# A change to a kernel

A Trainium2 kernel in raw Bass. Each change is traced through the code before it is run; then its result is given, and at the end why.

## The inputs

From the reference program:

~~~python
D_MODEL = 1024
BATCH = 1
SEQ = 256
DEPTH = 1
DEC_BATCH = 8
DEC_SEQ = 1
PAST_LEN = 2048
PAGE_SIZE = 128
GLA_HEADS = 4
GLA_KEY_WIDTH = D_MODEL // 2
GLA_VAL_WIDTH = D_MODEL
GLA_DK = GLA_KEY_WIDTH // GLA_HEADS
GLA_DV = GLA_VAL_WIDTH // GLA_HEADS
GLA_GATE_RANK = 16
GLA_GATE_TAU = 16.0
GLA_CHUNK = 64
RG_WIDTH = D_MODEL
RG_BLOCKS = 8
RG_BLOCK_W = RG_WIDTH // RG_BLOCKS
CONV_W = 4
RG_C = 8.0
N_BRANCH = 2
N_IN = 2 * GLA_KEY_WIDTH + 2 * GLA_VAL_WIDTH + GLA_GATE_RANK + RG_WIDTH + N_BRANCH * D_MODEL
N_EXPERTS = 32
TOP_K = 4
D_EXPERT = D_MODEL
SWIGLU_LIMIT = 7.0
SWIGLU_ALPHA = 1.702
MOE_BLOCK = 128
DEEPNORM_ALPHA = (2.0 * DEPTH) ** 0.25
DEEPNORM_BETA = (8.0 * DEPTH) ** -0.25
LN_EPS = 1e-5
kernel_name = 'gla_rglru_moe_deepnorm_step'
~~~

The reference program's inputs, by name, type and shape:

~~~text
x_prompt: float32 [1, 256, 1024]
x_sample: float32 [8, 1, 1024]
state_gla: float32 [1, 8, 4, 128, 256]
state_rglru: float32 [1, 8, 1024]
state_conv: float32 [1, 8, 3, 1024]
ln1_g: float32 [1, 1024]
ln1_b: float32 [1, 1024]
w_in: float32 [1, 1024, 6160]
gla_w_a2: float32 [1, 16, 512]
gla_b_a: float32 [1, 512]
gla_norm_g: float32 [1, 1024]
rg_conv_w: float32 [1, 4, 1024]
rg_conv_b: float32 [1, 1024]
rg_w_a: float32 [1, 8, 128, 128]
rg_b_a: float32 [1, 1024]
rg_w_x: float32 [1, 8, 128, 128]
rg_b_x: float32 [1, 1024]
rg_lambda: float32 [1, 1024]
b_merge: float32 [1, 2048]
w_branch: float32 [1, 2, 1024, 1024]
w_o: float32 [1, 1024, 1024]
ln2_g: float32 [1, 1024]
ln2_b: float32 [1, 1024]
router_w: float32 [1, 1024, 32]
router_b: float32 [1, 32]
moe_w_gu: float32 [1, 32, 1024, 2048]
moe_b_gu: float32 [1, 32, 2048]
moe_w_down: float32 [1, 32, 1024, 1024]
moe_b_down: float32 [1, 32, 1024]
~~~

## The kernel

This version passes the check below. Parts that the changes do not touch are left out, as marked.

~~~python
from contextlib import ExitStack
import concourse.bass as bass
from concourse import mybir
F32 = mybir.dt.float32
BF16 = mybir.dt.bfloat16
I32 = mybir.dt.int32
ALU = mybir.AluOpType
ACT = mybir.ActivationFunctionType
AX_X = mybir.AxisListType.X
P = 128
D = 1024
NB = D // P
SEQ, DEC = 256, 8
T = SEQ + DEC
H, DK, DV = 4, 128, 256
CH = 64
NCH = SEQ // CH
RANK = 16
CW = 4
CIN = CW - 1 + SEQ + DEC * CW
COUT = CIN - (CW - 1)
E = 32
CAP = 64
PAIRS = E // 2
PASSES = -(-T // CAP)
F = D
ALPHA = 2.0 ** 0.25
EPS = 1e-5
LIMIT, SWISH = 7.0, 1.702
TILES = [(0, P), (P, P), (2 * P, DEC)]
NT = len(TILES)
FAR = 4096.0
WCOL = 256
SLOT = NB * T
PACK = {}
# ... lines 36 to 41 left out
NPACK = _at
OUT_CONVP, OUT_CONVS, OUT_HP, OUT_HS = 0, 24, 24 + 192, 24 + 192 + 8
NOUT = OUT_HS + NB * DEC
# ... lines 45 to 58 left out
def build(nc, xT, w_in, w_branch, w_o, gla_w_a2, rg_w_a, rg_w_x, state_gla, pack, b_gu, ln1_g, ln1_b, ln2_g, ln2_b,
# ... lines 60 to 67 left out
    def add_tiles(name, matrix, col, blocks):
        for b in range(0, blocks, 2):
            tiles.append((name, b, matrix, col + b * P))
    add_tiles("xr", w_in[0], xr0, NB)
# ... lines 72 to 76 left out
    add_tiles("b1", w_branch[0, 1], 0, NB)
    add_tiles("b0", w_branch[0, 0], 0, NB)
    add_tiles("wo", w_o[0], 0, NB)
    tile_of = {f"{n}{b + j}": (i, j) for i, (n, b, _, _) in enumerate(tiles) for j in range(2)}
    with ExitStack() as ctx:
        def sb(name, shape, dt=F32):
            return ctx.enter_context(nc.sbuf_tensor(name, shape, dt))
        def ps(name, shape):
            return ctx.enter_context(nc.psum_tensor(name, shape, F32))
        def sem(name):
            return ctx.enter_context(nc.semaphore(name))
        gu_w = sb("gu_w", [P, NB, 2 * F])
        dn_w = sb("dn_w", [P, NB, D])
        ring = dn_w[:, :, :].rearrange("p (s a) n -> p s (a n)", a=2).rearrange("p s (k n) -> p s k n", n=WCOL)
        gate_w = gu_w[:, 7, :].rearrange("p (w n d) -> p w n d", w=2, n=NB)
        dstate = [gu_w[:, 5 + i // 2, (i % 2) * D:(i % 2 + 1) * D] for i in range(4)]
        x_in = sb("x_in", [P, NB, T])
        arena = sb("arena", [P, 10 * SLOT])
        def slot(i, first=0, size=SLOT):
            return arena[:, i * SLOT + first:i * SLOT + first + size]
        def blocks(ap, n):
            return ap.rearrange("p (n t) -> p n t", n=n)
        HALF = H * T
        cin = blocks(slot(0, 0, NB * CIN), NB)
        xc = blocks(slot(2), NB)
        rgate = blocks(slot(3), NB)
        igate = blocks(slot(4), NB)
        decay = blocks(slot(5), NB)
        root = blocks(slot(6), NB)
        ctmp = slot(6, 0, 2 * COUT).rearrange("p (a n) -> p a n", a=2)
# ... lines 107 to 135 left out
        HF = F // 2
# ... lines 137 to 147 left out
        b3 = slot(1, 1024, F).bitcast(BF16)[0:3 * E, :]
        braw = gu_w[0:3 * E, 4, :]
        y2 = slot(0, 0, NT * D).rearrange("p (t n) -> p t n", t=NT)
        consts = sb("consts", [P, NPACK])
        def con(name):
            a, w = PACK[name]
            return consts[:, a:a + w]
# ... lines 155 to 157 left out
        before = sb("before", [P, P])
# ... lines 159 to 162 left out
        low_w = sb("low_w", [P, NB, RANK])
# ... lines 164 to 194 left out
        NRX = (PASSES + 1) * E
# ... lines 196 to 205 left out
        GATE, UP, DOWN, ACTT = (pool4[:, i, :] for i in range(4))
        GATH, SCAT, SCAT2 = ub, ob, ub
        last_bank = [ub[:, 0, :], ub[:, 1, :], ob[:, 1, :], pool4[:, 2, :], pool4[:, 3, :], ob[:, 0, :]]
        tile_in = [sem(f"tile_in{i}") for i in range(4)]
        filled = [sem(f"filled{i}") for i in range(4)]
        drained = [sem(f"drained{i}") for i in range(4)]
        x_landed, pack_in, low_in, a2_in, gate_in = (sem(n) for n in ("x_landed", "pack_in", "low_in", "a2_in", "gate_in"))
        ln_in, ln2_in, rb_in, bdn_in = (sem(n) for n in ("ln_in", "ln2_in", "rb_in", "bdn_in"))
        dst_in = [sem(f"dst_in{i}") for i in range(4)]
        dst_out = [sem(f"dst_out{i}") for i in range(4)]
# ... lines 216 to 232 left out
        braw_in, b3_step, oh_ready = sem("braw_in"), sem("b3_step"), sem("oh_ready")
# ... lines 234 to 245 left out
        def bank(name):
            return pool4[:, job[name] % 4, :]
        def open_job(eng, name):
            i = job[name]
            if i >= 4:
                eng.wait_ge(drained[i % 4], i // 4)
        def wait_filled(eng, name):
            eng.wait_ge(filled[job[name] % 4], job[name] // 4 + 1)
        def wait_drained(eng, name):
            eng.wait_ge(drained[job[name] % 4], job[name] // 4 + 1)
        fl = lambda name: filled[job[name] % 4]
        dr = lambda name: drained[job[name] % 4]
        class Steps:
            def __init__(self, eng, s):
                self.eng, self.s, self.n, self.base = eng, s, 0, 0
            def done(self, ins):
                ins.then_inc(self.s, 1)
                self.n += 1
            def settle(self):
                self.eng.wait_ge(self.s, self.base + self.n)
        def moe_loops(eng, body):
            with eng.Fori(0, PAIRS) as pair:
                body(pair, pair)
            eng.wait_ge(flag_done, 1)
            over = eng.value_load(flag[0:1, 0:1], min_val=0, max_val=1)
            with eng.If(over == 1):
                with eng.Fori(1, PASSES) as turn:
                    with eng.Fori(0, PAIRS) as pair:
                        body(turn * PAIRS + pair, pair)
        block = ctx.enter_context(nc.Block())
        @block.sync
        def _(sp):
            sp.dma_start(x_in[:, :, :], xT).then_inc(x_landed, 16)
            for i, (name, b, matrix, col) in enumerate(tiles):
                if i >= 4:
                    former = tiles[i - 4]
                    wait_filled(sp, f"{former[0]}{former[1] + 1}")
                sp.dma_start(ring[:, i % 4, :, :],
                             matrix[:, col:col + WCOL].rearrange("(k p) n -> p k n", p=P)).then_inc(tile_in[i % 4], 16)
                if i == 0:
                    sp.dma_start(consts[:, :], pack).then_inc(pack_in, 16)
                    sp.dma_start(low_w[:, :, :], w_in[0, :, low0:low0 + RANK].rearrange("(k p) n -> p k n", p=P)
                                 ).then_inc(low_in, 16)
                    sp.dma_start(a2[:, :], gla_w_a2[0]).then_inc(a2_in, 16)
                if i == 2:
                    for part in range(3):
                        sp.dma_start(braw[part * E:(part + 1) * E, :], b_gu[0]).then_inc(braw_in, 16)
                if i == 1:
                    sp.dma_start(gate_w[:, 0, :, :], rg_w_a[0].rearrange("n c d -> c n d")).then_inc(gate_in, 16)
                    sp.dma_start(gate_w[:, 1, :, :], rg_w_x[0].rearrange("n c d -> c n d")).then_inc(gate_in, 16)
            sp.wait_ge(b3_step, 9)
            for i in range(4):
                sp.wait_ge(dst_out[i], 32)
            def body(it, pair):
                for j in range(2):
                    n = it * 2 + j
                    for k in range(NB):
                        sp.wait_ge(gu_used, n * NB + k + 1)
                        sp.dma_start(gu_w[:, k, :], w_gu[0, bass.ds(pair * 2 + j, 1), k * P:(k + 1) * P, :]
                                     .rearrange("e p n -> (e p) n")).then_inc(gu_in[k], 16)
                    for k in range(NB):
                        sp.wait_ge(dn_used, n * NB + k + 1)
                        sp.dma_start(dn_w[:, k, :], w_down[0, bass.ds(pair * 2 + j, 1), k * P:(k + 1) * P, :]
                                     .rearrange("e p n -> (e p) n")).then_inc(dn_in[k], 16)
            moe_loops(sp, body)
            for t, (first, rows) in enumerate(TILES):
                sp.wait_ge(y2_done, t + 1)
                dst = y_prompt[0, first:first + rows, :] if t < 2 else y_sample.rearrange("b s d -> (b s) d")
                sp.dma_start(dst, y2[0:rows, t, :]).then_inc(stored, 16)
            sp.wait_ge(stored, 16 * NT)
        @block.gpsimd
        def _(pool):
# ... lines 318 to 336 left out
            for part in range(3):
                pool.wait_ge(pool_c, 10 + part)
                g.iota(which[part * E:(part + 1) * E, :], pattern=[[0, CAP]], base=0, channel_multiplier=1,
                       allow_small_or_imprecise_dtypes=True).then_inc(pool_c, 1)
            pool.wait_ge(pool_c, 13)
            g.iota(eid[:, 0:E], pattern=[[1, E]], base=0, channel_multiplier=0,
                   allow_small_or_imprecise_dtypes=True).then_inc(pool_c, 1)
            pool.wait_ge(pool_c, 14)
            g.memset(eid[:, E:E + 1], 0.0).then_inc(pool_c, 1)
            pool.wait_ge(braw_in, 48)
            n = 0
            for part in range(3):
                r = slice(part * E, (part + 1) * E)
                if n:
                    pool.wait_ge(b3_step, n)
                for _ in range(part):
                    g.tensor_copy(b3[r, :], braw[r, :]).then_inc(b3_step, 1)
                    pool.wait_ge(b3_step, n + 1)
                    g.tensor_tensor(braw[r, :], braw[r, :], b3[r, :], ALU.subtract).then_inc(b3_step, 1)
                    n += 2
                    pool.wait_ge(b3_step, n)
                g.tensor_copy(b3[r, :], braw[r, :]).then_inc(b3_step, 1)
                n += 1
            pool.wait_ge(b3_step, n)
            pool.wait_ge(pool_c, 15)
            for b in range(DEC):
                i = b % 4
                if b >= 4:
                    pool.wait_ge(d_done, b - 3)
                    pool.wait_ge(od_full, b - 3)
                    pool.dma_start(gla_sample[0, b - 4].rearrange("h p v -> p h v"),
                                   dstate[i].rearrange("p (h v) -> p h v", h=H)).then_inc(dst_out[i], 16)
                    pool.wait_ge(dst_out[i], 16)
                pool.dma_start(dstate[i].rearrange("p (h v) -> p h v", h=H),
                               state_gla[0, b].rearrange("h p v -> p h v")).then_inc(dst_in[i], 16)
                if b == 3:
                    pool.dma_start(rb[:, :], router_b.partition_broadcast(P).rearrange("p a e -> p (a e)")).then_inc(rb_in, 16)
            for b in range(4, DEC):
                pool.wait_ge(d_done, b + 1)
                pool.wait_ge(od_full, b + 1)
                pool.dma_start(gla_sample[0, b].rearrange("h p v -> p h v"),
# ... lines 378 to 401 left out
            for i, t in enumerate((2, 0, 1)):
                rows = TILES[t][1]
                y = rest[t][0:rows, :]
                if t == 2:
                    pool.wait_ge(xp_hi, 2)
                    g.tensor_tensor(y, x1[0:rows, t, :], xparts[t][0][0:rows, :], ALU.subtract).then_inc(xp_r1_small, 1)
                else:
                    pool.wait_ge(xp_r2, i)
                pool.wait_ge(xp_mid, i + 1)
                g.tensor_tensor(y, y, xparts[t][1][0:rows, :], ALU.subtract).then_inc(xp_r2, 1)
            for i in range(4):
                pool.wait_ge(dst_out[i], 32)
        @block.tensor
        def _(pe):
            mm = nc.tensor.matmul
            def project(name, rhs):
                i, half = tile_of[name]
                pe.wait_ge(tile_in[i % 4], 16 * (i // 4 + 1))
                open_job(pe, name)
                for k in range(NB):
                    last = mm(bank(name)[:, 0:T], ring[:, i % 4, k, half * P:(half + 1) * P], rhs[:, k, :],
                              start=(k == 0), stop=(k == NB - 1))
                last.then_inc(fl(name), 1)
            def turn(name, pieces):
                open_job(pe, name)
                for out, in_ in pieces:
                    rows = in_.shape[0]
                    last = nc.tensor.transpose(out, in_, ident[0:rows, 0:rows])
                last.then_inc(fl(name), 1)
            pe.wait_ge(x_landed, 16)
            for n in range(NB):
                project(f"xr{n}", x_in)
            open_job(pe, "low")
            pe.wait_ge(low_in, 16)
            for k in range(NB):
                last = mm(bank("low")[0:RANK, 0:T], low_w[:, k, :], x_in[:, k, :], start=(k == 0), stop=(k == NB - 1))
            last.then_inc(fl("low"), 1)
            for n in range(H):
                project(f"k{n}", x_in)
            pe.wait_ge(gate_in, 32)
            for n in range(NB):
                pe.wait_ge(conv_done, n + 1)
                for w, name in enumerate((f"r{n}", f"i{n}")):
                    open_job(pe, name)
                    mm(bank(name)[:, 0:T], gate_w[:, w, n, :], xc[:, n, :], start=True, stop=True).then_inc(fl(name), 1)
            for n in range(H):
                project(f"q{n}", x_in)
            for n in range(NB):
                project(f"v{n}", x_in)
            wait_drained(pe, "low")
            pe.wait_ge(a2_in, 16)
            for h in range(H):
                open_job(pe, f"z{h}")
                mm(bank(f"z{h}")[:, 0:T], a2[:, h * DK:(h + 1) * DK], lowT[:, :], start=True, stop=True
                   ).then_inc(fl(f"z{h}"), 1)
            for n in range(NB):
                project(f"g{n}", x_in)
            pe.wait_ge(pool_c, 10)
            for n in range(NB):
                wait_drained(pe, f"v{n}")
# ... lines 462 to 471 left out
            for c in range(NCH):
                p0, cols = (c % 2) * CH, slice(c * CH, (c + 1) * CH)
                for h in range(H):
                    g = 2 * h + c // 2
                    last = mm(bank("sc")[p0:p0 + CH, g * CH:(g + 1) * CH], ke[:, h, cols], qe[:, h, cols],
                              start=True, stop=True)
            last.then_inc(fl("sc"), 1)
            def chunk(c):
                t, p0, cols = c // 2, (c % 2) * CH, slice(c * CH, (c + 1) * CH)
                rows = slice(p0, p0 + CH)
                if c == 2:
                    pe.wait_ge(o_read, 1)
                for h in range(H):
                    out = ob[rows, h // 2, (h % 2) * DV:(h % 2 + 1) * DV]
                    if c:
                        pe.wait_ge(s_done, (c - 1) * H + h + 1)
                    last = mm(out, scs[rows, 2 * h + t, :], vtok[rows, t, h * DV:(h + 1) * DV],
                              start=True, stop=(c == 0))
                    if c:
                        last = mm(out, qe[:, h, cols], Sg[:, h, :], start=False, stop=True)
                last.then_inc(o_full, 1)
                for h in range(H):
                    if c and h % 2 == 0:
                        pe.wait_ge(s_done, (c - 1) * H + h + 2)
                    last = mm(ub[:, h // 2, (h % 2) * DV:(h % 2 + 1) * DV], kdt[rows, t, h * DK:(h + 1) * DK],
                              vtok[rows, t, h * DV:(h + 1) * DV], start=True, stop=True)
                    if h % 2:
                        last.then_inc(u_full, 1)
            for name in [f"vt{t}{s}" for t in range(NT) for s in range(2)] + [f"kt{t}" for t in range(NT)] + ["sc"]:
                wait_drained(pe, name)
            for c in range(NCH):
                chunk(c)
                project(f"m{2 * c}", x_in)
                project(f"m{2 * c + 1}", x_in)
            pe.wait_ge(o_read, 2)
            for b in range(DEC):
                pe.wait_ge(km_done, b + 1)
# ... lines 509 to 512 left out
                    last = mm(ub[:, h // 2, (h % 2) * DV:(h % 2 + 1) * DV], km[:, b % 2, h * DK:(h + 1) * DK],
                              vtok[0:DEC, 2, h * DV:(h + 1) * DV], start=True, stop=True)
                last.then_inc(d_full, 1)
                project(f"m{NB + b}", x_in)
                pe.wait_ge(d_done, b + 1)
                for n in range(NB):
                    h, col = n // 2, (n % 2) * P
# ... lines 520 to 556 left out
            def logits(k):
                wait_drained(pe, f"xt{k}")
                return mm(ob[0:E, 0, 0:T], router_w[:, k, :], x1T[:, k, :], start=(k == 0), stop=(k == NB - 1))
# ... lines 560 to 580 left out
            def gather():
                for n in range(NB):
                    for t in range(NT):
                        for part in range(3):
                            last = mm(GATH[:, n // 4, n % 4 * P:(n % 4 + 1) * P], xparts[t][part][:, n * P:(n + 1) * P],
                                      pick[:, t, :], start=(t == 0 and part == 0), stop=(t == NT - 1 and part == 2))
                last.then_inc(gath_done, 1)
            def turn_weights(done):
                for t, (first, rows) in enumerate(TILES):
                    last = nc.tensor.transpose(SCAT[:, 0, first:first + rows], wpick[0:rows, t, :],
                                               ident[0:rows, 0:rows])
                last.then_inc(done, 1)
# ... lines 593 to 597 left out
            def body(it, pair):
                for j in range(2):
                    n = it * 2 + j
                    if j == 0:
                        pe.wait_ge(xg_ready, it + 1)
                    pe.wait_ge(gu_read, n + 1)
                    pe.wait_ge(oh_ready, n + 1)
                    quarters = [((GATE, UP)[f // 2][f % 2 * CAP:(f % 2 + 1) * CAP, :], slice(f * HF, (f + 1) * HF))
                                for f in range(4)]
                    for out, cols in quarters:
                        mm(out, oh[:, :], b3[:, cols], start=True, stop=False)
                    for k in range(NB):
                        pe.wait_ge(gu_in[k], n * 16 + 16)
                        for out, cols in quarters:
                            last = mm(out, xg[:, k, j * CAP:(j + 1) * CAP], gu_w[:, k, cols],
                                      start=False, stop=(k == NB - 1))
                        last.then_inc(gu_used, 1)
                    if j == 0:
                        pe.wait_ge(wpicked, it + 1)
                        pe.wait_ge(scat_read, it * 5 + 1)
                        turn_weights(scat_done)
                        pe.wait_ge(eo_ready, n + 1)
                        for d in range(4):
                            pe.wait_ge(scat_read, it * 5 + 2 + max(d - 1, 0))
                            for x in range(2):
                                last = mm((SCAT, SCAT2)[d % 2][:, x, 0:T], eo[:, (2 * d + x) * P:(2 * d + x + 1) * P],
                                          swT, start=True, stop=True)
                            last.then_inc(scat_done, 1)
                    else:
                        pe.wait_ge(picked, it + 2)
                        pe.wait_ge(scat_read, it * 5 + 6)
                        gather()
                    pe.wait_ge(act_ready, n + 1)
                    for c in range(4):
                        last = nc.tensor.transpose(ACTT[:, c * P:(c + 1) * P], act_s[:, c * P:(c + 1) * P], ident[:, :])
                    last.then_inc(act_tr, 1)
                    pe.wait_ge(actt_ready, n + 1)
                    pe.wait_ge(eo_ready, n + 1)
                    for k in range(NB):
                        pe.wait_ge(dn_in[k], n * 16 + 16)
                        for s in range(2):
                            last = mm(DOWN[s * CAP:(s + 1) * CAP, :], act_t[:, k % 4, k // 4 * CAP:(k // 4 + 1) * CAP],
                                      dn_w[:, k, s * HF:(s + 1) * HF], start=(k == 0), stop=(k == NB - 1))
                        last.then_inc(dn_used, 1)
# ... lines 642 to 661 left out
        def _(sc):
            me = Steps(sc, act)
            a = nc.scalar.activation
            sc.wait_ge(pack_in, 16)
            me.done(a(sp_[:, 0, :], con("lam"), ACT.Abs))
            me.settle()
            me.done(a(sp_[:, 0, :], sp_[:, 0, :], ACT.Exp, scale=-1.0))
            me.settle()
            a(sp_[:, 1, :], sp_[:, 0, :], ACT.Ln, bias=1.0).then_inc(z_ln, 1)
            for n in range(NB):
                wait_filled(sc, f"xr{n}")
                nc.scalar.copy(cin[:, n, CW - 1:CW - 1 + SEQ], bank(f"xr{n}")[:, 0:SEQ])
                nc.scalar.copy(cin[:, n, 2 * (CW - 1) + SEQ:CIN:CW], bank(f"xr{n}")[:, SEQ:T]).then_inc(dr(f"xr{n}"), 1)
            wait_filled(sc, "low")
            nc.scalar.copy(lowT[:, :], bank("low")[0:RANK, 0:T]).then_inc(dr("low"), 1)
            for h in range(H):
                wait_filled(sc, f"k{h}")
                nc.scalar.copy(kT[:, h, :], bank(f"k{h}")[:, 0:T]).then_inc(dr(f"k{h}"), 1)
            for n in range(NB):
                for name, dst, bias in ((f"r{n}", rgate, "b_r"), (f"i{n}", igate, "b_i")):
                    wait_filled(sc, name)
                    a(dst[:, n, :], bank(name)[:, 0:T], ACT.Sigmoid, bias=con(bias)[:, n:n + 1]).then_inc(dr(name), 1)
            for h in range(H):
                wait_filled(sc, f"q{h}")
                nc.scalar.mul(qT[:, h, :], bank(f"q{h}")[:, 0:T], DK ** -0.5).then_inc(dr(f"q{h}"), 1)
            sc.wait_ge(z_min, 1)
            for n in range(NB):
                wait_drained(sc, f"r{n}")
            for n in range(NB):
# ... lines 691 to 693 left out
            for n in range(4):
                wait_filled(sc, f"v{n}")
                nc.scalar.copy(vT[:, n, :], bank(f"v{n}")[:, 0:T]).then_inc(dr(f"v{n}"), 1)
            sc.wait_ge(rg_root, 1)
            a(root, root, ACT.Sqrt).then_inc(rg_rooted, 1)
            for n in range(4, NB):
                wait_filled(sc, f"v{n}")
                nc.scalar.copy(vT[:, n, :], bank(f"v{n}")[:, 0:T]).then_inc(dr(f"v{n}"), 1)
            sc.wait_ge(rg_done, 2)
            for h in range(H):
                wait_filled(sc, f"z{h}")
                a(zb[:, h, :], bank(f"z{h}")[:, 0:T], ACT.Abs, bias=con("b_a")[:, h:h + 1]).then_inc(z_abs, 1)
# ... lines 706 to 714 left out
            for n in range(NB):
                wait_filled(sc, f"g{n}")
                a(gT[:, n, :], bank(f"g{n}")[:, 0:T], ACT.Sigmoid).then_inc(gsig, 1)
            for t, (first, rows) in enumerate(TILES):
                for s in range(2):
                    name = f"vt{t}{s}"
                    wait_filled(sc, name)
                    nc.scalar.copy(vtok[0:rows, t, s * 512:(s + 1) * 512], bank(name)[0:rows, :]).then_inc(dr(name), 1)
            def merge_gate(n):
                wait_filled(sc, f"m{n}")
                dst = mgla[:, n, :] if n < NB else mrg[:, n - NB, :]
                a(dst, bank(f"m{n}")[:, 0:T], ACT.Sigmoid, bias=con("b_merge")[:, n:n + 1]).then_inc(dr(f"m{n}"), 1)
            sc.wait_ge(gla_in, 5)
            for name in ("kt0", "kt1", "kt2"):
                wait_filled(sc, name)
            for c in range(NCH):
                if c % 2 == 1:
                    sc.wait_ge(o_full, c + 1)
                    nc.scalar.copy(otok[:, c // 2, :], ob[:, :, :].rearrange("p a n -> p (a n)")).then_inc(o_read, 1)
                merge_gate(2 * c)
                merge_gate(2 * c + 1)
            for b in range(DEC):
                merge_gate(NB + b)
            sc.wait_ge(od_full, DEC)
            nc.scalar.copy(odT[:, :, :].rearrange("p n b -> p (n b)"), ob[:, 0, 0:NB * DEC]).then_inc(od_sb, 1)
            sc.wait_ge(o_var, 1)
            a(rs[:, 0, 0:2 * H], rs[:, 0, 0:2 * H], ACT.Sqrt).then_inc(o_std, 1)
            for s in range(2):
                wait_filled(sc, f"od{s}")
                nc.scalar.copy(otok[0:DEC, 2, s * 512:(s + 1) * 512], bank(f"od{s}")[0:DEC, :]).then_inc(dr(f"od{s}"), 1)
            sc.wait_ge(o_var, 2)
            a(rs[0:DEC, 0, 2 * H:3 * H], rs[0:DEC, 0, 2 * H:3 * H], ACT.Sqrt).then_inc(o_std, 1)
# ... lines 747 to 755 left out
            def x1_hi(t):
                rows = TILES[t][1]
                if t == 2:
                    sc.wait_ge(x1_small, 2)
                    sc.wait_ge(xp_zero, 3)
                else:
                    sc.wait_ge(x1_done, t + 1)
                nc.scalar.copy(xparts[t][0][0:rows, :], x1[0:rows, t, :]).then_inc(xp_hi, 1)
            def x1_mid(t):
                rows = TILES[t][1]
                if t == 2:
                    sc.wait_ge(xp_r1_small, 1)
                else:
                    sc.wait_ge(xp_r1, t + 1)
                nc.scalar.copy(xparts[t][1][0:rows, :], rest[t][0:rows, :]).then_inc(xp_mid, 1)
# ... lines 771 to 791 left out
            def body(it, pair):
                for j in range(2):
                    n = it * 2 + j
                    sc.wait_ge(gclip, n + 1)
                    a(sbuf_, gbuf, ACT.Sigmoid, scale=SWISH).then_inc(sig_done, 1)
                    sc.wait_ge(act_tr, n + 1)
                    nc.scalar.copy(act_t, ACTT.rearrange("p (c s) -> p c s", c=4)).then_inc(actt_ready, 1)
                    if j == 1:
                        sc.wait_ge(gath_done, it + 2)
                        nc.scalar.copy(xg, GATH[:, :, :].rearrange("p a n -> p (a n)").rearrange("p (n c) -> p n c", n=NB)
                                       ).then_inc(xg_ready, 1)
                    sc.wait_ge(dn_used, n * NB + 2 * NB)
                    sc.wait_ge(scat_done, it * 5 + 5)
                    for s in range(2):
                        last = nc.scalar.copy(eo[j * CAP:(j + 1) * CAP, s * HF:(s + 1) * HF],
                                              DOWN[s * CAP:(s + 1) * CAP, :])
                    last.then_inc(eo_ready, 1)
            moe_loops(sc, body)
            nc.scalar.copy(rs[0:1, 0, 1:2], ident[0:1, 0:1]).then_inc(eo_last, 1)
            for t, (first, rows) in enumerate(TILES):
                sc.wait_ge(y2_var, t + 1)
                a(rs1[0:rows, 0, t:t + 1], rs1[0:rows, 0, t:t + 1], ACT.Sqrt).then_inc(y2_std, 1)
        @block.vector
        def _(v):
            me = Steps(v, dve)
            V = nc.vector
            stt, tt, ts = V.scalar_tensor_tensor, V.tensor_tensor, V.tensor_scalar
            me.done(V.memset(cin[:, :, 0:CW - 1], 0.0))
            v.wait_ge(pack_in, 16)
            me.done(V.tensor_copy(cin[:, :, CW - 1 + SEQ:CIN].rearrange("p n (b f) -> p n b f", f=CW)[:, :, :, 0:CW - 1],
                                  con("conv0").rearrange("p (n b f) -> p n b f", n=NB, b=DEC)))
# ... lines 823 to 830 left out
            for n in range(NB):
                wait_drained(v, f"xr{n}")
                w = lambda j: conv_w[:, n, j:j + 1]
                tmp = ctmp[:, 0, :]
# ... lines 835 to 920 left out
            def k_row(b):
                ts(km[:, b % 2, :], kdt[0:DEC, 2, :], ident[0:DEC, b:b + 1], None, ALU.mult).then_inc(km_done, 1)
# ... lines 923 to 964 left out
            def normalise(t):
                rows = TILES[t][1]
                for h in range(H):
                    o = otok[0:rows, t, h * DV:(h + 1) * DV]
                    last = ts(o, o, mv[0:rows, t, h, 0:1], rs[0:rows, 1, t * H + h:t * H + h + 1], ALU.subtract, ALU.mult)
                last.then_inc(o_norm, 1)
# ... lines 971 to 991 left out
            for n in range(NB):
                wait_drained(v, f"m{n}")
                wait_drained(v, f"b1{n}")
            for n in range(NB):
                wait_filled(v, f"b0{n}")
                me.done(tt(mgla[:, n, :], bank(f"b0{n}")[:, 0:T], mgla[:, n, :], ALU.mult))
                me.settle()
                tt(merged[:, n, :], merged[:, n, :], mgla[:, n, :], ALU.add).then_inc(dr(f"b0{n}"), 1)
            v.wait_ge(x_landed, 16)
            for n in range(NB):
                wait_filled(v, f"wo{n}")
                stt(yT[:, n, :], x_in[:, n, :], ALPHA, bank(f"wo{n}")[:, 0:T], ALU.mult, ALU.add).then_inc(dr(f"wo{n}"), 1)
                if n in (1, 3):
                    V.memset(xparts[2][n // 2], 0.0).then_inc(xp_zero, 1)
# ... lines 1006 to 1067 left out
            v.wait_ge(sel_done, 4)
            tt(ex[:, :, :], lg[:, :, :], mx[:, :, 0:1].to_broadcast([P, NT, E]), ALU.subtract).then_inc(lg_done, 1)
            me.done(ts(eq[:, :, :], sel[:, :, :], -FAR, FAR, ALU.mult, ALU.add))
            me.settle()
# ... lines 1072 to 1076 left out
            def choose(first):
                tt(pick.rearrange("p t (j c) -> p t j c", j=2), iota4,
                   rankx[:, :, first].unsqueeze(3).to_broadcast([P, NT, 2, CAP]), ALU.is_equal).then_inc(picked, 1)
# ... lines 1080 to 1083 left out
            v.wait_ge(pool_c, 15)
            def one_hot(first):
                ts(oh[:, :], which[:, :], eid[:, first], None, ALU.is_equal).then_inc(oh_ready, 1)
            v.wait_ge(b3_step, 9)
            one_hot(slice(0, 1))
            v.wait_ge(ex_done, 1)
            me.done(tt(ex[:, :, :], ex[:, :, :], sel[:, :, :], ALU.mult))
# ... lines 1091 to 1106 left out
            def body(it, pair):
                me.n, me.base = 0, it * STEP + base
                for j in range(2):
                    n = it * 2 + j
                    e = pair * 2 + j
                    v.wait_ge(gu_used, n * NB + 2 * NB)
                    ts(gbuf, GATE, LIMIT, None, ALU.min).then_inc(gclip, 1)
                    ts(ubuf, UP, LIMIT, -LIMIT, ALU.min, ALU.max).then_inc(gu_read, 1)
                    one_hot(bass.ds(e + 1, 1))
                    if j == 0:
                        v.wait_ge(scat_done, it * 5 + 1)
                        V.tensor_copy(swT, SCAT[:, 0, 0:T]).then_inc(scat_read, 1)
                    v.wait_ge(gclip, n + 1)
                    v.wait_ge(gu_read, n + 2)
                    me.done(stt(tbuf, ubuf, 1.0, gbuf, ALU.add, ALU.mult))
                    me.settle()
                    v.wait_ge(sig_done, n + 1)
                    tt(act_s, tbuf, sbuf_, ALU.mult).then_inc(act_ready, 1)
                    if j == 0:
                        v.wait_ge(scat_read, it * 5 + 2)
                        for d in range(4):
                            v.wait_ge(scat_done, it * 5 + 2 + d)
                            y = yacc[:, 2 * d:2 * d + 2, :]
                            tt(y, y, (SCAT, SCAT2)[d % 2][:, :, 0:T], ALU.add).then_inc(scat_read, 1)
                        tt(wpick.rearrange("p t (j c) -> p t j c", j=2), pick.rearrange("p t (j c) -> p t j c", j=2),
                           wtx[:, :, bass.ds(pair * 2, 2)].unsqueeze(3).to_broadcast([P, NT, 2, CAP]), ALU.mult
                           ).then_inc(wpicked, 1)
                        v.wait_ge(wpicked, it + 2)
                        v.wait_ge(gath_done, it + 1)
                        choose(bass.ds(it * 2 + 2, 2))
                assert me.n == STEP, me.n
            STEP = 2
# ... lines 1139 to 1158 left out
            def finish(t):
                rows = TILES[t][1]
                y = y2[0:rows, t, :]
                me.done(stt(y, y, mv1[0:rows, t, 0:1], ln2[0:rows, 0, :], ALU.subtract, ALU.mult))
                v.wait_ge(y2_std, t + 1)
                me.done(V.reciprocal(rs1[0:rows, 1, t:t + 1], rs1[0:rows, 0, t:t + 1]))
                me.settle()
                stt(y, y, rs1[0:rows, 1, t:t + 1], ln2[0:rows, 1, :], ALU.mult, ALU.add).then_inc(y2_done, 1)
# ... lines 1167 to 1181 left out
_NAMES = ("xT", "w_in", "w_branch", "w_o", "gla_w_a2", "rg_w_a", "rg_w_x", "state_gla", "pack", "moe_b_gu", "ln1_g", "ln1_b",
          "ln2_g", "ln2_b", "router_b", "moe_w_gu", "moe_w_down", "moe_b_down")
_OUTS = (("y_prompt", (1, SEQ, D)), ("y_sample", (DEC, 1, D)), ("gla_prompt", (1, 1, H, DK, DV)),
         ("gla_sample", (1, DEC, H, DK, DV)), ("small", (P, NOUT)))
def kernel(**inputs):
# ... lines 1187 to 1190 left out
    def channels(a):
        a = np.moveaxis(a, -1, 0)
        a = a.reshape((-1, P) + a.shape[1:])
        return np.moveaxis(a, 1, 0)
# ... lines 1195 to 1208 left out
    for name in _NAMES:
        a = np.ascontiguousarray(x[name])
        arrays[f"in_{name}"] = a
        args.append(nc.dram_tensor(f"in_{name}", a.shape, mybir.dt.from_np(a.dtype), kind="ExternalInput").ap())
    for name, shape in _OUTS:
        args.append(nc.dram_tensor(f"out_{name}", shape, F32, kind="ExternalOutput").ap())
# ... lines 1215 to 1217 left out
    def rows(a, inner):
        a = a.reshape((P, NB) + inner)
        return np.moveaxis(a, (1, 0), (-2, -1)).reshape(inner + (D,))
# ... lines 1221 to 1227 left out
~~~

## The check

Each version is built for the chip and then run in the instruction-level simulator with its race detector on. The run must end, and the outputs must be finite and agree with the reference within bounds. A version can fail by a data race, a semaphore race, a deadlock, NaN or inf, wrong values, a read of memory that it has not written, or a refusal by the build. The simulator fills memory that was never written with NaN and refuses most reads of bytes that still belong to an earlier tile. The race detector takes semaphore waits and drains, with what follows from them, as order. Queue order serves between TensorE's matmuls and transposes, except in the row-tile case below; on another engine it does not order a compute instruction's write after an earlier compute instruction's read, whatever the distance. It also counts as data races, when nothing orders them, two engines on one PSUM bank and 32-partition quadrant, reads included; two matmuls from different row tiles of one tiling mode into one bank and quadrant; and two Pool instructions in which different Q7 cores both read or both write the same 16 partitions, the cores being counted from each operand's start partition. A wait on an engine's compute instruction covers its earlier compute instructions. Most reads of SBUF or PSUM bytes last written under another tensor's name are refused, padding included.

## Change 1, to the kernel above

~~~diff
--- before.py
+++ after.py
@@ -3,6 +3,7 @@
 from concourse import mybir
 F32 = mybir.dt.float32
 BF16 = mybir.dt.bfloat16
+F32R = mybir.dt.float32r
 I32 = mybir.dt.int32
 ALU = mybir.AluOpType
 ACT = mybir.ActivationFunctionType
@@ -20,6 +21,7 @@
 CIN = CW - 1 + SEQ + DEC * CW
 COUT = CIN - (CW - 1)
 E = 32
+SPLITS = 3
 CAP = 64
 PAIRS = E // 2
 PASSES = -(-T // CAP)
@@ -78,6 +80,9 @@
     add_tiles("b0", w_branch[0, 0], 0, NB)
     add_tiles("wo", w_o[0], 0, NB)
     tile_of = {f"{n}{b + j}": (i, j) for i, (n, b, _, _) in enumerate(tiles) for j in range(2)}
+    split_jobs = [f"{n}{b}" for n, m in (("xr", NB), ("k", H), ("q", H), ("v", NB), ("g", NB), ("m", 2 * NB)) for b in range(m)]
+    NSPLIT = len(split_jobs)
+    split_of = {n: p for p, n in enumerate(split_jobs)}
     with ExitStack() as ctx:
         def sb(name, shape, dt=F32):
             return ctx.enter_context(nc.sbuf_tensor(name, shape, dt))
@@ -85,12 +90,20 @@
             return ctx.enter_context(nc.psum_tensor(name, shape, F32))
         def sem(name):
             return ctx.enter_context(nc.semaphore(name))
+        gu_at = -(-nc.sbuf_base // 32) * 32
         gu_w = sb("gu_w", [P, NB, 2 * F])
         dn_w = sb("dn_w", [P, NB, D])
         ring = dn_w[:, :, :].rearrange("p (s a) n -> p s (a n)", a=2).rearrange("p s (k n) -> p s k n", n=WCOL)
         gate_w = gu_w[:, 7, :].rearrange("p (w n d) -> p w n d", w=2, n=NB)
         dstate = [gu_w[:, 5 + i // 2, (i % 2) * D:(i % 2 + 1) * D] for i in range(4)]
         x_in = sb("x_in", [P, NB, T])
+        WB = NB * P
+        xh = nc.alloc_sbuf_tensor_at("xh", [P, NB, T], F32R, offset=gu_at + 4 * (NB * 2 * F + NB * D))
+        wh = [nc.alloc_sbuf_tensor_at(f"wh{i}", [P, NB, P], F32R, offset=gu_at + 8 * i * WB) for i in range(SPLITS)]
+        wl = [nc.alloc_sbuf_tensor_at(f"wl{i}", [P, NB, P], F32R, offset=gu_at + 8 * i * WB + 4 * WB) for i in range(SPLITS)]
+        xl_most = nc.alloc_sbuf_tensor_at("xl_most", [P, NB - 1, T], F32R, offset=gu_at + 8 * SPLITS * WB)
+        xl_rest = sb("xl_rest", [P, T], F32R)
+        xl = [xl_most[:, k, :] for k in range(NB - 1)] + [xl_rest[:, :]]
         arena = sb("arena", [P, 10 * SLOT])
         def slot(i, first=0, size=SLOT):
             return arena[:, i * SLOT + first:i * SLOT + first + size]
@@ -100,6 +113,7 @@
         cin = blocks(slot(0, 0, NB * CIN), NB)
         xc = blocks(slot(2), NB)
         rgate = blocks(slot(3), NB)
+        x_raw = blocks(slot(4), NB)
         igate = blocks(slot(4), NB)
         decay = blocks(slot(5), NB)
         root = blocks(slot(6), NB)
@@ -209,6 +223,8 @@
         tile_in = [sem(f"tile_in{i}") for i in range(4)]
         filled = [sem(f"filled{i}") for i in range(4)]
         drained = [sem(f"drained{i}") for i in range(4)]
+        x_hi, x_lo, w_hi, w_lo_first, w_lo = (sem(n) for n in ("x_hi", "x_lo", "w_hi", "w_lo_first", "w_lo"))
+        x_again = sem("x_again")
         x_landed, pack_in, low_in, a2_in, gate_in = (sem(n) for n in ("x_landed", "pack_in", "low_in", "a2_in", "gate_in"))
         ln_in, ln2_in, rb_in, bdn_in = (sem(n) for n in ("ln_in", "ln2_in", "rb_in", "bdn_in"))
         dst_in = [sem(f"dst_in{i}") for i in range(4)]
@@ -255,6 +271,12 @@
             eng.wait_ge(drained[job[name] % 4], job[name] // 4 + 1)
         fl = lambda name: filled[job[name] % 4]
         dr = lambda name: drained[job[name] % 4]
+        def raw_block(p):
+            i, half = tile_of[split_jobs[p]]
+            return ring[:, i % 4, :, half * P:(half + 1) * P]
+        def wait_raw(eng, p):
+            i = tile_of[split_jobs[p]][0]
+            eng.wait_ge(tile_in[i % 4], 16 * (i // 4 + 1))
         class Steps:
             def __init__(self, eng, s):
                 self.eng, self.s, self.n, self.base = eng, s, 0, 0
@@ -275,7 +297,7 @@
         block = ctx.enter_context(nc.Block())
         @block.sync
         def _(sp):
-            sp.dma_start(x_in[:, :, :], xT).then_inc(x_landed, 16)
+            sp.dma_start(x_raw, xT).then_inc(x_landed, 16)
             for i, (name, b, matrix, col) in enumerate(tiles):
                 if i >= 4:
                     former = tiles[i - 4]
@@ -287,13 +309,16 @@
                     sp.dma_start(low_w[:, :, :], w_in[0, :, low0:low0 + RANK].rearrange("(k p) n -> p k n", p=P)
                                  ).then_inc(low_in, 16)
                     sp.dma_start(a2[:, :], gla_w_a2[0]).then_inc(a2_in, 16)
+                if name == "b1" and b == NB - 2:
+                    wait_filled(sp, f"m{2 * NB - 1}")
+                    sp.dma_start(x_in[:, :, :], xT).then_inc(x_again, 16)
                 if i == 2:
                     for part in range(3):
                         sp.dma_start(braw[part * E:(part + 1) * E, :], b_gu[0]).then_inc(braw_in, 16)
                 if i == 1:
                     sp.dma_start(gate_w[:, 0, :, :], rg_w_a[0].rearrange("n c d -> c n d")).then_inc(gate_in, 16)
                     sp.dma_start(gate_w[:, 1, :, :], rg_w_x[0].rearrange("n c d -> c n d")).then_inc(gate_in, 16)
-            sp.wait_ge(b3_step, 9)
+            sp.wait_ge(b3_step, 5)
             for i in range(4):
                 sp.wait_ge(dst_out[i], 32)
             def body(it, pair):
@@ -343,22 +368,32 @@
                    allow_small_or_imprecise_dtypes=True).then_inc(pool_c, 1)
             pool.wait_ge(pool_c, 14)
             g.memset(eid[:, E:E + 1], 0.0).then_inc(pool_c, 1)
+            def low_part(p):
+                pool.wait_ge(w_hi, p + 1)
+                if p > 2:
+                    pool.wait_ge(w_lo, p - 2)
+                g.tensor_tensor(wl[p % SPLITS][:, :, :], raw_block(p), wh[p % SPLITS][:, :, :], ALU.subtract
+                                ).then_inc(w_lo, 1)
+            BIASED = 15
+            for p in range(2, BIASED):
+                low_part(p)
+            pool.wait_ge(w_lo, BIASED - 2)
             pool.wait_ge(braw_in, 48)
-            n = 0
-            for part in range(3):
-                r = slice(part * E, (part + 1) * E)
-                if n:
-                    pool.wait_ge(b3_step, n)
-                for _ in range(part):
-                    g.tensor_copy(b3[r, :], braw[r, :]).then_inc(b3_step, 1)
-                    pool.wait_ge(b3_step, n + 1)
+            def bias_part(part):
+                r = slice(part * E, 3 * E)
+                if part:
                     g.tensor_tensor(braw[r, :], braw[r, :], b3[r, :], ALU.subtract).then_inc(b3_step, 1)
-                    n += 2
-                    pool.wait_ge(b3_step, n)
+                    pool.wait_ge(b3_step, 2 * part)
                 g.tensor_copy(b3[r, :], braw[r, :]).then_inc(b3_step, 1)
-                n += 1
-            pool.wait_ge(b3_step, n)
+                pool.wait_ge(b3_step, 2 * part + 1)
             pool.wait_ge(pool_c, 15)
+            bias_part(0)
+            for p in range(BIASED, NSPLIT - NB - 4):
+                low_part(p)
+                if p == NSPLIT - 2 * NB + 2:
+                    pool.wait_ge(w_lo, p - 1)
+                    bias_part(1)
+                    bias_part(2)
             for b in range(DEC):
                 i = b % 4
                 if b >= 4:
@@ -366,11 +401,14 @@
                     pool.wait_ge(od_full, b - 3)
                     pool.dma_start(gla_sample[0, b - 4].rearrange("h p v -> p h v"),
                                    dstate[i].rearrange("p (h v) -> p h v", h=H)).then_inc(dst_out[i], 16)
+                    low_part(NSPLIT - NB + b)
                     pool.wait_ge(dst_out[i], 16)
                 pool.dma_start(dstate[i].rearrange("p (h v) -> p h v", h=H),
                                state_gla[0, b].rearrange("h p v -> p h v")).then_inc(dst_in[i], 16)
                 if b == 3:
                     pool.dma_start(rb[:, :], router_b.partition_broadcast(P).rearrange("p a e -> p (a e)")).then_inc(rb_in, 16)
+                    for p in range(NSPLIT - NB - 4, NSPLIT - NB + 4):
+                        low_part(p)
             for b in range(4, DEC):
                 pool.wait_ge(d_done, b + 1)
                 pool.wait_ge(od_full, b + 1)
@@ -422,22 +460,35 @@
                     last = mm(bank(name)[:, 0:T], ring[:, i % 4, k, half * P:(half + 1) * P], rhs[:, k, :],
                               start=(k == 0), stop=(k == NB - 1))
                 last.then_inc(fl(name), 1)
+            def project_x(name):
+                p = split_of[name]
+                pe.wait_ge(w_hi, p + 1)
+                pe.wait_ge(*((w_lo_first, p + 1) if p < 2 else (w_lo, p - 1)))
+                open_job(pe, name)
+                h, l = wh[p % SPLITS], wl[p % SPLITS]
+                for k in range(NB):
+                    if p == 0:
+                        pe.wait_ge(x_lo, k + 1)
+                    for w, x in ((h, xh[:, k, :]), (h, xl[k]), (l, xh[:, k, :])):
+                        last = mm(bank(name)[:, 0:T], w[:, k, :], x, start=(k == 0 and w is h and x is not xl[k]),
+                                  stop=(k == NB - 1 and w is l))
+                last.then_inc(fl(name), 1)
             def turn(name, pieces):
                 open_job(pe, name)
                 for out, in_ in pieces:
                     rows = in_.shape[0]
                     last = nc.tensor.transpose(out, in_, ident[0:rows, 0:rows])
                 last.then_inc(fl(name), 1)
+            for n in range(NB):
+                project_x(f"xr{n}")
             pe.wait_ge(x_landed, 16)
-            for n in range(NB):
-                project(f"xr{n}", x_in)
             open_job(pe, "low")
             pe.wait_ge(low_in, 16)
             for k in range(NB):
-                last = mm(bank("low")[0:RANK, 0:T], low_w[:, k, :], x_in[:, k, :], start=(k == 0), stop=(k == NB - 1))
+                last = mm(bank("low")[0:RANK, 0:T], low_w[:, k, :], x_raw[:, k, :], start=(k == 0), stop=(k == NB - 1))
             last.then_inc(fl("low"), 1)
             for n in range(H):
-                project(f"k{n}", x_in)
+                project_x(f"k{n}")
             pe.wait_ge(gate_in, 32)
             for n in range(NB):
                 pe.wait_ge(conv_done, n + 1)
@@ -445,9 +496,9 @@
                     open_job(pe, name)
                     mm(bank(name)[:, 0:T], gate_w[:, w, n, :], xc[:, n, :], start=True, stop=True).then_inc(fl(name), 1)
             for n in range(H):
-                project(f"q{n}", x_in)
-            for n in range(NB):
-                project(f"v{n}", x_in)
+                project_x(f"q{n}")
+            for n in range(NB):
+                project_x(f"v{n}")
             wait_drained(pe, "low")
             pe.wait_ge(a2_in, 16)
             for h in range(H):
@@ -455,7 +506,7 @@
                 mm(bank(f"z{h}")[:, 0:T], a2[:, h * DK:(h + 1) * DK], lowT[:, :], start=True, stop=True
                    ).then_inc(fl(f"z{h}"), 1)
             for n in range(NB):
-                project(f"g{n}", x_in)
+                project_x(f"g{n}")
             pe.wait_ge(pool_c, 10)
             for n in range(NB):
                 wait_drained(pe, f"v{n}")
@@ -501,8 +552,8 @@
                 wait_drained(pe, name)
             for c in range(NCH):
                 chunk(c)
-                project(f"m{2 * c}", x_in)
-                project(f"m{2 * c + 1}", x_in)
+                project_x(f"m{2 * c}")
+                project_x(f"m{2 * c + 1}")
             pe.wait_ge(o_read, 2)
             for b in range(DEC):
                 pe.wait_ge(km_done, b + 1)
@@ -513,7 +564,7 @@
                     last = mm(ub[:, h // 2, (h % 2) * DV:(h % 2 + 1) * DV], km[:, b % 2, h * DK:(h + 1) * DK],
                               vtok[0:DEC, 2, h * DV:(h + 1) * DV], start=True, stop=True)
                 last.then_inc(d_full, 1)
-                project(f"m{NB + b}", x_in)
+                project_x(f"m{NB + b}")
                 pe.wait_ge(d_done, b + 1)
                 for n in range(NB):
                     h, col = n // 2, (n % 2) * P
@@ -662,6 +713,20 @@
         def _(sc):
             me = Steps(sc, act)
             a = nc.scalar.activation
+            def high_part(p):
+                if p >= NSPLIT:
+                    return
+                if p >= SPLITS:
+                    wait_filled(sc, split_jobs[p - SPLITS])
+                wait_raw(sc, p)
+                nc.scalar.copy(wh[p % SPLITS][:, :, :], raw_block(p)).then_inc(w_hi, 1)
+            def after(name):
+                high_part(split_of[name] + SPLITS)
+            sc.wait_ge(x_landed, 16)
+            for k in range(NB):
+                nc.scalar.copy(xh[:, k, :], x_raw[:, k, :]).then_inc(x_hi, 1)
+            for p in range(SPLITS):
+                high_part(p)
             sc.wait_ge(pack_in, 16)
             me.done(a(sp_[:, 0, :], con("lam"), ACT.Abs))
             me.settle()
@@ -672,11 +737,13 @@
                 wait_filled(sc, f"xr{n}")
                 nc.scalar.copy(cin[:, n, CW - 1:CW - 1 + SEQ], bank(f"xr{n}")[:, 0:SEQ])
                 nc.scalar.copy(cin[:, n, 2 * (CW - 1) + SEQ:CIN:CW], bank(f"xr{n}")[:, SEQ:T]).then_inc(dr(f"xr{n}"), 1)
+                after(f"xr{n}")
             wait_filled(sc, "low")
             nc.scalar.copy(lowT[:, :], bank("low")[0:RANK, 0:T]).then_inc(dr("low"), 1)
             for h in range(H):
                 wait_filled(sc, f"k{h}")
                 nc.scalar.copy(kT[:, h, :], bank(f"k{h}")[:, 0:T]).then_inc(dr(f"k{h}"), 1)
+                after(f"k{h}")
             for n in range(NB):
                 for name, dst, bias in ((f"r{n}", rgate, "b_r"), (f"i{n}", igate, "b_i")):
                     wait_filled(sc, name)
@@ -684,6 +751,7 @@
             for h in range(H):
                 wait_filled(sc, f"q{h}")
                 nc.scalar.mul(qT[:, h, :], bank(f"q{h}")[:, 0:T], DK ** -0.5).then_inc(dr(f"q{h}"), 1)
+                after(f"q{h}")
             sc.wait_ge(z_min, 1)
             for n in range(NB):
                 wait_drained(sc, f"r{n}")
@@ -694,11 +762,13 @@
             for n in range(4):
                 wait_filled(sc, f"v{n}")
                 nc.scalar.copy(vT[:, n, :], bank(f"v{n}")[:, 0:T]).then_inc(dr(f"v{n}"), 1)
+                after(f"v{n}")
             sc.wait_ge(rg_root, 1)
             a(root, root, ACT.Sqrt).then_inc(rg_rooted, 1)
             for n in range(4, NB):
                 wait_filled(sc, f"v{n}")
                 nc.scalar.copy(vT[:, n, :], bank(f"v{n}")[:, 0:T]).then_inc(dr(f"v{n}"), 1)
+                after(f"v{n}")
             sc.wait_ge(rg_done, 2)
             for h in range(H):
                 wait_filled(sc, f"z{h}")
@@ -715,6 +785,7 @@
             for n in range(NB):
                 wait_filled(sc, f"g{n}")
                 a(gT[:, n, :], bank(f"g{n}")[:, 0:T], ACT.Sigmoid).then_inc(gsig, 1)
+                after(f"g{n}")
             for t, (first, rows) in enumerate(TILES):
                 for s in range(2):
                     name = f"vt{t}{s}"
@@ -724,6 +795,7 @@
                 wait_filled(sc, f"m{n}")
                 dst = mgla[:, n, :] if n < NB else mrg[:, n - NB, :]
                 a(dst, bank(f"m{n}")[:, 0:T], ACT.Sigmoid, bias=con("b_merge")[:, n:n + 1]).then_inc(dr(f"m{n}"), 1)
+                after(f"m{n}")
             sc.wait_ge(gla_in, 5)
             for name in ("kt0", "kt1", "kt2"):
                 wait_filled(sc, name)
@@ -816,6 +888,12 @@
             me = Steps(v, dve)
             V = nc.vector
             stt, tt, ts = V.scalar_tensor_tensor, V.tensor_tensor, V.tensor_scalar
+            for k in range(NB):
+                v.wait_ge(x_hi, k + 1)
+                tt(xl[k], x_raw[:, k, :], xh[:, k, :], ALU.subtract).then_inc(x_lo, 1)
+            for p in range(2):
+                v.wait_ge(w_hi, p + 1)
+                tt(wl[p][:, :, :], raw_block(p), wh[p][:, :, :], ALU.subtract).then_inc(w_lo_first, 1)
             me.done(V.memset(cin[:, :, 0:CW - 1], 0.0))
             v.wait_ge(pack_in, 16)
             me.done(V.tensor_copy(cin[:, :, CW - 1 + SEQ:CIN].rearrange("p n (b f) -> p n b f", f=CW)[:, :, :, 0:CW - 1],
@@ -997,7 +1075,7 @@
                 me.done(tt(mgla[:, n, :], bank(f"b0{n}")[:, 0:T], mgla[:, n, :], ALU.mult))
                 me.settle()
                 tt(merged[:, n, :], merged[:, n, :], mgla[:, n, :], ALU.add).then_inc(dr(f"b0{n}"), 1)
-            v.wait_ge(x_landed, 16)
+            v.wait_ge(x_again, 16)
             for n in range(NB):
                 wait_filled(v, f"wo{n}")
                 stt(yT[:, n, :], x_in[:, n, :], ALPHA, bank(f"wo{n}")[:, 0:T], ALU.mult, ALU.add).then_inc(dr(f"wo{n}"), 1)
@@ -1084,7 +1162,7 @@
             v.wait_ge(pool_c, 15)
             def one_hot(first):
                 ts(oh[:, :], which[:, :], eid[:, first], None, ALU.is_equal).then_inc(oh_ready, 1)
-            v.wait_ge(b3_step, 9)
+            v.wait_ge(b3_step, 5)
             one_hot(slice(0, 1))
             v.wait_ge(ex_done, 1)
             me.done(tt(ex[:, :, :], ex[:, :, :], sel[:, :, :], ALU.mult))
~~~

### Trace

1. Hunks in order.
- `F32R`, `SPLITS = 3`; `split_jobs`: xr 8, k 4, q 4, v 8, g 8, m 16, so NSPLIT = 48.
- `gu_at`; `xh` laid over `x_in`; `wh`/`wl`, `xl_most` over `gu_w`; new `xl_rest` (1056 bytes); `x_raw` in slot 4, shared with `igate`.
- Semaphores `x_hi, x_lo, w_hi, w_lo_first, w_lo, x_again`.
- SP: x loads into `x_raw`; reload of `x_in` inside tile b1/6; `b3_step` wait 5.
- Pool: `low_part`, interleaved first with `bias_part`, then with dstate traffic.
- PE: `project_x`, three matmuls per k. ACT: `high_part`, `after`. DVE: `xl`, first two `wl`; waits `x_again`, `b3_step` 5.

2. Addresses. `gu_w` is 8·2048·4 = 65536 bytes per partition, `dn_w` 32768. WB = 1024, so `wh0` is 0..4095, `wl0` 4096..8191, and the third pair ends at 24576. `xl_most` starts there, 7·264·4 = 7392, ending 31968. Row 4 of `gu_w` (`braw`) starts at 4·8192 = 32768; dstate begins at row 5, 40960; `gate_w` is row 7, 57344. No overlap. `xh` at 98304 equals `x_in` if allocation is contiguous and 32-aligned; both preceding sizes are multiples of 32. `gu_at` rounds `sbuf_base` up to 32. Growth is 1056 bytes; the total cannot be formed from the printed lines.

3. Does a fixed-address alloc move the base? `alloc_sbuf_tensor_at` takes an offset; whether it affects the stack is not printed. Its use with overlap is evidently intended aliasing.

4. Reads under another name. `xh` is written by ACT as `xh`, read by PE and DVE as `xh`. `x_in` is written by the reload and read by DVE under `x_in`. `wh`/`wl` are written under their names. `gu_w` rows are later loaded whole by SP before PE reads. `x_raw` is an arena slice, same tensor as `igate`. Every name has a writer before its first read.

5. Is `igate` written while `x_raw` is still read? ACT writes `igate[0]` after `wait_filled(i0)`. PE issues i0 after low and k0..k3 in order, and filled i0 covers PE's earlier low matmuls. DVE's reads of `x_raw` carry `x_lo`; PE waited `x_lo` 8 in `project_x(xr0)`, and ACT waits on filled. Closed. Other users of slot 4 before that: cin is slot 0, NB·CIN = 8·(3+256+32) = 2328 against SLOT 2112, so it spills into slot 1 only. `ctmp` is slot 6. `xc` slot 2.

6. float32r operands. `wh` and `xh` are written by ACT as F32R, `xl` and `wl` by DVE/Pool as F32R. Both operands of each matmul are F32R. The N = 264, M = 128. `start` is true only for the first matmul at k=0: `w is h and x is not xl[k]`. In the list, `(h, xh[:,k,:])` start=True; `(h, xl[k])` has x the same list object as `xl[0]`, so start False; `(l, xh)`: w is l, False. `stop` on the l matmul at k=7. Since `h` is not `l`, correct. Precision: hi·hi + hi·lo + lo·hi with rounded lo is close to fp32.

7. Does the Pool subtract work? `raw_block(p)` fp32, `wh` f32r, output f32r; all elementwise. Values are read back as fp32, so raw − hi is exact then rounded.

8. Ring of wh: `high_part(p)` waits filled of job p−3, then wait_raw, then writes `wh[p%3]`. Readers: PE (filled covers) and Pool's `low_part(p-3)`; PE waited for `w_lo >= p-3-1`, which counts low_part(p−3): low_parts from p=2 give w_lo 1, so `w_lo >= p-1` after low_part(p). PE's filled p−3 follows that. Closed through PE. For p=3,4, DVE's `w_lo_first` covers likewise. Job p=5: w_lo ≥ 1. Good.

9. `wl[p%3]` write by Pool: waits `w_hi >= p+1`; high_part(p) waited for filled(p−3), so PE finished reading `wl`. Write-after-write with low_part(p−3): also `w_lo >= p-2`. At p=3 `w_lo >= 1` covers p=2; p=3 writes wl0, whose former writer is DVE's p=0, covered through PE. Good.

10. Ring tile reuse. SP waits `wait_filled` for the second job of the former tile. Raw tile readers are now ACT (w_hi) and Pool (w_lo), or for the first two jobs DVE (`w_lo_first`) in Pool's place; PE's job waited for both, so filled covers them. Split order equals tile order? Tiles hidden: xr, then five lines omitted; `tile_of` must contain names in order; k, q, v, g, m plausible. The `low` columns come separately.

11. Drained/filled semaphores: does ACT's `high_part(p)` wait on filled(p−3) block? `after(xr0)` → high_part(3), waits filled xr0, already met. wait_raw(3): tile 1. `after(xr3)` → 6, tile 3. `after(xr5)` → 8, tile 4, which needs filled xr1. Fine. `after(xr7)` → p=10, k2, tile 5, needs xr3. `after(k3)` → q2 (p 14), tile 7. `after(q3)` → p 18. v0..: fine. PE needs for v0 w_hi 17: p=16 is done by after(q1). For g0 (p 24): high_part(24) is after(v5). g3..: p=27 is after(g0), and PE has g0 in flight. m0 (p 32) is after(g5). m1..m2 in after g6, g7; m3 (p35) is after(m0). PE's m3 follows m2 and chunk(1); ACT in c=0 does merge m0, m1, giving 35, 36. In c=1 ACT waits o_full 2, issued by PE in chunk(1) before m2. m4 is p=36, from after m1. Then c=2, chunk 2 waits `o_read` 1, done by ACT at c=1 before merge m2. Good. m8+b: p=40+b from after(m(5+b)). m8 needs after(m5), ACT c=2. Good.

12. Filled reuse order: `wait_filled(sc, job p-3)` inside high_part needs no further increments to be unambiguous; PE is in order. With ACT reading filled counts later than PE increments, ≥ holds.

13. Pool sequencing for deadlock. low_part 2..14; low_part(14) needs w_hi 15, after(k3), which needs only k3. PE's q2 (p 14) needs w_lo 13. Then `wait_ge(braw_in, 48)`: issued by SP at i=2. bias_part(0): b3 copy into slot 1 at byte offset 1024 floats. Slot 1 also holds part of cin: 2328−2112 = 216 floats; b3 begins at 1024. Other hidden users of slot 1 exist; write time moved later, for pieces 1 and 2 to p = 48−16+2 = 34, still before dstate traffic. Earlier code had b3 finished early, persisting the same region. So contents are held throughout as before.

14. bias_part start partitions: part 0 copies rows 0:96; part 1 `slice(32,96)` 64 partitions starting at 32; part 2 `slice(64,96)`. Is a 64-partition span from 32 legal? The Trainium skill does not say that a compute operand is bounded by span from its start. Race rule on Pool: cores counted from each operand's start partition. Here part 0 writes b3 rows 0:96 with core c on 16c. Part 1's start 32: core 0 handles 32..47, which core 2 wrote before; ordered by `b3_step` wait: part 0 ends with `wait_ge(b3_step, 1)`, part 1 subtract then wait 2, copy, wait 3; part 2 subtract, 4, copy, 5. Total 5 matches. Numerically: rows 0:32 hi, 32:64 second, 64:96 third. Same as before.

15. The span question remains as legality: a start at 32 with 64 rows. The kernel otherwise uses 32-row slices there, or whole tiles. No printed line or rule refuses the wider slice, so legality stays a residual risk, not a finding.

16. Pool against dstate. The loads now start after `low_part(35)`, needing w_hi 36 from `after(m0)`; m0 needs no dstate. At b=3, low_parts 36..43: p=43 needs `after(m8)`. PE issues m8 in its b=0 pass, needing `w_lo` for p=40 (w_hi 41 from `after(m5)`), and before its wait for `d_done` 1. No cycle. At b=4, low_part(44) needs `after(m9)`, PE's b=1. At b=7, low_part(47) needs `after(m12)`, PE's b=4, whose dstate load Pool issued at b=4. The count closes. The ACT loop `merge_gate(NB + b)` does not wait for `od_full` in between.

17. x reload. SP waits filled m15, which covers all PE reads of `xh`, and through `x_lo` the DVE reads. DVE waits `x_again` 16 before `x_in`. The later ring tiles b0 and wo follow on SP; PE's b1/6 is already issued before that wait, so nothing circles.

18. `gu_w` expert loads. Rows 0 to 3 overlay `wh`, `wl` and `xl_most`; SP has passed filled m15 by then. Row 4 waits `b3_step` 5, after the last bias copy; rows 5 and 6 wait dst_out.

19. DVE start. `xl[k]` waits `x_hi` k+1; `wl0`, `wl1` wait `w_hi` 1 and 2. ACT reaches high_part(0..2) after the eight x copies with no DVE dependence. PE's first wait `w_lo` 1 for p=2 is reached by Pool after its constants; those left-out lines are not guessed at.

20. Left-out parts (kernel, mixer_jobs, norm_stats) could hide another `x_in` reader; nothing printed shows one. Weighing: no race, cycle or unwritten read was found. The riskiest new access is the `wh[p % SPLITS]` overwrite against Pool's read, closed by `wait_filled(sc, split_jobs[p - SPLITS])` with PE's `w_lo` wait. The residual risk is a build refusal of the 64-row slice from partition 32 or of the overlaid tensors. The forecast is a pass.

Verdict before the run: it passes the check (chance of passing: 66 in 100).

### Result

The version was refused by the build.

~~~text
AssertionError: TensorTensor input 0 (gu_w) accesses 64 partitions starting at partition 32; an SBUF/PSUM operand of a non-DMA instruction must start at partition 0 (up to 128 partitions), 64 (up to 64) or 32 or 96 (up to 32)
  line 1293, in kernel: build(nc, *args)
  line 341, in build: @block.gpsimd
  line 395, in _: bias_part(1)
  line 385, in bias_part: g.tensor_tensor(braw[r, :], braw[r, :], b3[r, :], ALU.subtract).then_inc(b3_step, 1)
~~~

## Trying a fix

The message names input 0 of the `TensorTensor`, `gu_w`: 64 partitions from partition 32, where at most 32 may follow. Steps 14 and 15 left this open. `braw` is a view of `gu_w`, and the change's `r = slice(part * E, 3 * E)` with E = 32 gives 0:96, 32:96 and 64:96. The first and last are legal. `bias_part(1)` is not, and its `tensor_copy` over the same `r` would break the same rule. A repair must keep three terms, and five `b3_step` increments unless the wait counts change too. The three row groups hold equal copies of `b_gu`, and `which` restarts at 0 in each, so the matmul with `oh` sums the terms in any order. Shrinking the slice from its end, to 0:96, 0:64 and 0:32, always starts at partition 0; cutting part 1 in two would need more increments and new wait counts.

~~~diff
--- before.py
+++ after.py
@@ -381,5 +381,5 @@
             pool.wait_ge(braw_in, 48)
             def bias_part(part):
-                r = slice(part * E, 3 * E)
+                r = slice(0, (3 - part) * E)
                 if part:
                     g.tensor_tensor(braw[r, :], braw[r, :], b3[r, :], ALU.subtract).then_inc(b3_step, 1)
~~~

Rows 64:96 keep the first term, 32:64 the second and 0:32 the third, so the bias sum is unchanged apart from order. Every operand starts at partition 0, which also gives each row the same Q7 core. The counts stay 1, 3 and 5, and no space is added. The remaining risk is a second fault behind the refusal: the float32r operands, the overlaid tensors, or a race near a left-out line. The traced waits make a pass more likely. Chance of passing: 75 in 100.

The patched version passed the check.

The run confirms that three slices from partition 0 build and that the outputs stay within the bounds; the patched version was not run on a chip. The patch cures the fault and gives up no overlap or part of the change. The claim above that cutting part 1 "would need more increments and new wait counts" is false: an increment on the second half alone keeps the counts, since a wait on it covers the first.

## Why change 1 failed

The deciding rule comes from the build's message: the start partition of a non-DMA operand in SBUF or PSUM limits how many partitions it may take, and start 32 leaves room for one group of `E` rows. Before the change, `r = slice(part * E, (part + 1) * E)` kept every operand of the bias split to one such group, which is legal at each of the three starts.

On a chip. The build refuses this version, so no program exists and nothing reaches a chip.

The trace in hindsight. Step 14 found the place: "Part 1's start 32", "64 partitions starting at 32", and asked whether it was legal. Step 15 then filed it as a residual risk because "No printed line or rule refuses the wider slice", which closes a step on the absence of a rule. The printed code gave a warning: the removed lines used 32 rows at every start, and the change doubled the width at start 32.

The printed code also has 64-row operands, but at legal starts: `rows = slice(p0, p0 + CH)` starts at 0 or 64 only. The patched version's 64-row slice starts at 0 as well.

To carry over. When a change merges or widens partition slices of a compute operand, work out start and count for each trip: from 0 up to 128, from 64 up to 64, from 32 or 96 up to 32.
